# A change to a kernel

A Trainium2 kernel in raw Bass. Each change is traced through the code before it is run; then its result is given, and at the end why.

## The inputs

From the reference program:

~~~python
D_MODEL = 1024
BATCH = 1
SEQ = 256
DEPTH = 2
GROUP_WIDTH = D_MODEL // 4
HEAD_DIM = 64
N_FOX_HEADS = GROUP_WIDTH // HEAD_DIM
N_DIL_HEADS = GROUP_WIDTH // HEAD_DIM
N_DIFF_HEADS = GROUP_WIDTH // HEAD_DIM
DIFF_HALF = HEAD_DIM // 2
S5_CH = 16
S5_GROUPS = GROUP_WIDTH // S5_CH
S5_STATE = 64
BLOCK = 128
DIL_PAIRS = ((128, 1), (512, 4), (2048, 16))
REL_BUCKETS = 32
REL_MAX_EXACT = REL_BUCKETS // 2
REL_MAX_DIST = 2048
N_KEYS = 128
N_EXPERTS = N_KEYS * N_KEYS
PEER_HEADS = 8
PEER_TOPK = 16
PEER_QDIM = 256
PEER_CHUNK = 128
RMS_EPS = 1e-6
SPLIT_SIZES = [GROUP_WIDTH, GROUP_WIDTH, GROUP_WIDTH, N_FOX_HEADS,
               GROUP_WIDTH, GROUP_WIDTH, GROUP_WIDTH,
               GROUP_WIDTH, GROUP_WIDTH, GROUP_WIDTH,
               GROUP_WIDTH]
SPLIT_POINTS = [int(v) for v in np.cumsum(SPLIT_SIZES)[:-1]]
IN_WIDTH = int(sum(SPLIT_SIZES))
kernel_name = "hybrid_fox_dilated_diff_s5_peer"
~~~

The reference program's inputs, by name, type and shape:

~~~text
x: float32 [1, 256, 1024]
w_in: float32 [2, 1024, 2564]
b_forget: float32 [2, 4]
w_out: float32 [2, 1024, 1024]
norm_mix: float32 [2, 1024]
norm_ffn: float32 [2, 1024]
fox_q_norm: float32 [2, 64]
fox_k_norm: float32 [2, 64]
dil_q_norm: float32 [2, 64]
dil_k_norm: float32 [2, 64]
diff_q_norm: float32 [2, 32]
diff_k_norm: float32 [2, 32]
diff_lambda: float32 [2, 4, 32]
diff_out_norm: float32 [2, 64]
rel_bias: float32 [32, 8]
s5_a_re: float32 [2, 16, 64]
s5_a_im: float32 [2, 16, 64]
s5_log_dt: float32 [2, 16]
s5_b_re: float32 [2, 16, 64, 16]
s5_b_im: float32 [2, 16, 64, 16]
s5_c_re: float32 [2, 16, 16, 64]
s5_c_im: float32 [2, 16, 16, 64]
s5_d: float32 [2, 16, 16]
s5_glu_w: float32 [2, 256, 256]
s5_glu_b: float32 [2, 256]
peer_wq: float32 [2, 1024, 2048]
peer_keys: float32 [2, 8, 2, 128, 128]
peer_u: float32 [2, 16384, 1024]
peer_v: float32 [2, 16384, 1024]
~~~

## The kernel

This version passes the check below. Parts that the changes do not touch are left out, as marked.

~~~python
import math
from contextlib import ExitStack
import numpy as np
import concourse.bass as bass
from concourse import mybir
ALU = mybir.AluOpType
ACT = mybir.ActivationFunctionType
AX = mybir.AxisListType.X
F32 = mybir.dt.float32
U32 = mybir.dt.uint32
P = 128
D = 1024
SEQ = 256
NB = SEQ // P
DEPTH = 2
KC = D // P
GW = D // 4
HD = 64
NH = GW // HD
DH = HD // 2
# ... lines 21 to 25 left out
PH, TOPK = 8, 16
HP = 2 * PH
SLOTS = PH * TOPK
# ... lines 29 to 31 left out
HELD = 2 * RING_G
# ... lines 33 to 37 left out
IN_SPLIT = [GW, GW, GW, NH, GW, GW, GW, GW, GW, GW, GW]
IN_ORDER = [7, 10, 8, 9, 1, 2, 0, 3, 5, 6, 4]
IN_W = sum(IN_SPLIT)
SU, FF = 3 * GW, 4 * GW
ZQ_W = FF + NH
KV_W = IN_W - ZQ_W
KEYS, VALS = 0, 3 * GW
BANK_CUTS = [0, 512, 1024, 1536, 1796, 2308, IN_W]
FIRST_CUTS = (0, 1024, 1796, IN_W)
WIN_SLOTS = 3
WIN_AT = 2560
GROUPS = (2, 2, 0, 1)
# ... lines 50 to 55 stand in the diff
R_BF = 384
R_LAM = 388
R_LC = 516
R_SD = 520
R_GB = 776
R_W = 1032
C_ID, C_GAIN = 0, 128
C_REST = C_GAIN + 2 * DEPTH * KC
C_TRI, C_ONE, C_MASK, C_TAU = C_REST, C_REST + 128, C_REST + 256, C_REST + 384
# ... lines 65 to 70 left out
S_CI = S_CR + GW
S_W = S_CI + GW
# ... lines 73 to 95 left out
def plan_steps():
    project = [[f"project {k}", f"project {k + 1}"] for k in range(0, KC, 2)]
    start = [["rows 0", "square 0"], ["mean 0", "project 0", "project 1"], ["project 2"], ["project 3", "project 4"],
             ["project 5"], ["row", "project 6", "project 7", "z"]]
    middle = [["s5 in", "lam", "qk sums"],
              ["bu", "qk scale 0"],
              ["keys 0", "turn back 0"],
              ["logits 0", "softmax 0", "turn back 1"],
              ["logits 2", "differ 0", "scan 0"],
              ["weights 0", "keys 1", "softmax 1", "scan 1"],
              ["heads 0", "logits 4", "differ 1", "qk scale 1"],
              ["weights 1", "logits 5", "softmax 2", "turn on 0"],
              ["keys 2", "weights 2", "heads 1", "inverse 2", "turn on 1"],
              ["heads 2", "logits 6", "co sums"],
              ["logits 7", "y 0", "softmax 3", "co scale"],
              ["weights 3", "y 1", "s5 out", "inverse 3"],
              ["heads 3", "gate rows"],
              ["glu", "mixed rows 0"],
              ["out 0", "gated"],
              ["mixed rows 1", "out 1"],
              ["out 2"],
              ["out 3"],
              ["rows 1", "square 1", "gain"],
              ["query 0", "mean 1"]]
    search = [["score 0", "query 1", "best 0"], ["score 1", "query 2", "best 1"], ["score 2", "pairs 0"],
              ["query 3", "ids 0"], ["score 3", "best 2"], ["best 3"]]
    spread = [["pairs 1"], [], ["ids 1"], [], ["pairs 2"], [], [], ["ids 2"], [], [], ["pairs 3"], [], [], ["ids 3"]]
    tail = [["pairs 1"], ["ids 1"], ["pairs 2"], ["ids 2"], ["pairs 3"], ["ids 3"]]
# ... lines 124 to 133 left out
    first = [["steps 0", "rows 0", "lines", "square 0", "phases 0", "sines 0", "mean 0", "tables 0"],
             ["columns 0", "columns 1", "columns 2", "columns 3", "z 0"],
             ["columns 4", "s5 in", "qk sums 1", "turned 0", "row", "columns 5", "bu", "qk scale 2", "lam"],
             ["keys 0", "columns 6", "columns 7", "turn back 0", "turn back 1", "z 1", "next square"],
             ["logits 0", "softmax 0", "next rows"],
             ["logits 2", "differ 0", "qk sums 2", "next mean", "scan 0"],
# ... lines 140 to 154 stand in the diff
             ["project 0", "project 1", "project 2", "pairs 1", "ids 1"],
             ["project 3", "project 4", "project 5", "pairs 2"],
             ["row", "project 6", "project 7", "ids 2", "z"]]
    behind = {13: ["pairs 3"], 14: ["ids 3"]}
    late = {18: ["steps 1", "phases 1"], 19: ["angles 0"], 20: ["angles 1", "angles 2"], 21: ["angles 3", "angles 4"],
            22: ["sines 1"], 23: ["tables 1"]}
    later = {1: ["blocks 1"], 6: ["turned 1"]}
    for n in range(PASSES):
        if n == 0:
            own = [[name for name in names if name.split()[0] in ("best", "pairs", "ids")] for names in inner]
            mixing = [[name for name in names if name.split()[0] not in ("best", "pairs", "ids")] for names in inner] + middle + search
# ... lines 166 to 169 left out
        for i in range(HALVES):
# ... lines 171 to 180 left out
            if n == 0 and i == 0:
                do(["query 3", "score 3"], n)
            if i == 0:
                plan.append(("rows of v", n, i))
# ... lines 185 to 192 left out
            if i:
                plan.append(("rows of v", n, i))
    plan.append(("gathered", PASSES - 1, 0))
    return plan
def trunk(nc, x_in, w_in, w_out, row_in, gain_ffn, s5_in, glu_w, peer_wq, keys_t, table_uv,
          rel_bias, const_in, bucket_in, out):
    ctx = ExitStack()
    with ctx:
# ... lines 201 to 205 left out
        W = sb("W", [P, 16384])
        x = sb("x", [P, NB, D])
        h = sb("h", [P, NB, D])
        hT = sb("hT", [P, KC, P])
        zkv = sb("zkv", [P, NB, KV_W])
        bias = sb("bias", [P, 2 * NH, SEQ])
# ... lines 212 to 218 left out
        ids = sb("ids", [P, NB, SLOTS], U32)
# ... lines 220 to 222 left out
        weights = sb("weights", [P, HELD])
# ... lines 224 to 226 left out
        wout_halves = [W[:, c0:c0 + 4096].rearrange("p (k n) -> p k n", k=KC // 2) for c0 in (8192, 4096)]
        wq_first = W[:, 12288:16384].rearrange("p (k n) -> p k n", k=KC)
        wq_slots = [W[:, 2560 + 4096 * i:6656 + 4096 * i].rearrange("p (k n) -> p k n", k=KC) for i in range(2)]
        ring_u, ring_v = ring[:, :, 0:D], ring[:, :, D:2 * D]
        pool = ring[:, :, :].rearrange("p a d -> p (a d)")
        wq_early = pool[:, 16384:20480].rearrange("p (k n) -> p k n", k=KC)
# ... lines 233 to 236 left out
        first_at = [t.rearrange("p (k n) -> p k n", k=KC) for t in (
            W[:, 8192:16384], pool[:, 0:KC * (FIRST_CUTS[2] - FIRST_CUTS[1])],
            pool[:, 8192:8192 + KC * (FIRST_CUTS[3] - FIRST_CUTS[2])])]
        T = W[:, 0:8192]
        ident, tri = cst[:, C_ID:C_ID + P], cst[:, C_TRI:C_TRI + P]
# ... lines 242 to 245 left out
        mixed = h
        def zq_of(n):
            return h[:, n % NB, :]
        def by(ap, n):
            return ap.rearrange("p (n k) -> p n k", k=n)
        cosT, sinT = by(s5t[:, 0:1024], P), by(s5t[:, 1024:2048], P)
        bT = by(s5t[:, 2048:2560], P)
        cR, cI = s5t[:, 2560:2816], s5t[:, 2816:3072]
        pbuf = by(T[:, 0:1024], SEQ)
        um = by(T[:, 0:1024], P)
        pT = by(T[:, 1024:2048], P)
        qm = T[:, 2048:3072]
        kT = T[:, 3072:3584].rearrange("p (i k) -> p i k", k=SEQ)
        ybuf, sbuf, gT = T[:, 3584:3840], T[:, 3840:4096], T[:, 1024:1280]
        s5a, s5b, s5c, s5d = [by(T[:, 4096 + 1024 * i:5120 + 1024 * i], P) for i in range(4)]
        sq = T[:, 4096:5632].rearrange("p (a n) -> p a n", a=2)
        sq_first = pool[:, 14336:14848].rearrange("p (a n) -> p a n", a=2)
        gain_f, gain_rows = T[0:1, 1024:2048], T[:, 1024:2048]
        co_sq, skip = T[:, 7168:7424], T[:, 7424:7680]
        v16, i16f, best = by(T[:, 0:256], TOPK), by(T[:, 256:512], TOPK), by(T[:, 512:640], TOPK)
        posf, idf = T[:, 640:768], [T[:, 768:896], T[:, 896:1024]]
        i16, pos = by(T[:, 1024:1280].bitcast(U32), TOPK), by(T[:, 1280:1408].bitcast(U32), TOPK)
        posd = T[:, 1408:1536].bitcast(U32)
        cand = by(T[:, 1536:2048], 2 * P)
        hit = T[:, 2048:2560].rearrange("p (n k a) -> p n k a", k=TOPK, a=TOPK)
        v16_kept, i16_kept = by(last_keys[:, 0:64], TOPK), by(last_keys[:, 64:128].bitcast(U32), TOPK)
        late_cand = by(W[:, 10752:11264], 2 * P)
        late_hit = W[:, 11264:11776].rearrange("p (n k a) -> p n k a", k=TOPK, a=TOPK)
        late_best, late_pos = by(W[:, 11776:11808], TOPK), by(W[:, 11808:11840].bitcast(U32), TOPK)
        late_posd, late_posf, late_i16f = W[:, 11840:11872].bitcast(U32), W[:, 11872:11904], by(W[:, 11904:11968], TOPK)
        late_idf = [W[:, 11968:12000], W[:, 12000:12032]]
        kts, z_f = by(key_rows[:, :], NK), small[:, 412:416]
        qts, sc2 = by(W[:, 10752:11776], P), by(W[:, 11776:12288], NK)
        next_hT = diag
        mix_rstd, ffn_rstd = [small[:, 8 + b:9 + b] for b in range(NB)], [small[:, 408 + b:409 + b] for b in range(NB)]
        def gain_cols(n, i):
            c0 = C_GAIN + (2 * (n // NB) + i) * KC
            return cst[:, c0:c0 + KC]
        ps = ctx.enter_context(nc.psum_tensor("ps", [P, 8, 512], F32))
# ... lines 285 to 296 left out
        first_in = [sem(f"first_in{k}") for k in range(KC)]
# ... lines 298 to 305 left out
        chunk_used, z_ps, z_dve, z_act = sem("chunk_used"), sem("z_ps"), sem("z_dve"), sem("z_act")
# ... lines 307 to 312 left out
        pT_ps, pT_ready, o_ps, o_used = sem("pT_ps"), sem("pT_ready"), sem("o_ps"), sem("o_used")
        co_inv, co_rstd, co_ready = sem("co_inv"), sem("co_rstd"), sem("co_ready")
        uT_ps, um_ready, bu_ps, bu_used = sem("uT_ps"), sem("um_ready"), sem("bu_ps"), sem("bu_used")
        s5_state, y_ps, y_ready, g_ready = sem("s5_state"), sem("y_ps"), sem("y_ready"), sem("g_ready")
        gT_ps, gT_ready, glu_ps, glu_sum, glu_sig, mixed_ready = (
            sem("gT_ps"), sem("gT_ready"), sem("glu_ps"), sem("glu_sum"), sem("glu_sig"), sem("mixed_ready"))
        gain_ps, mT_ps, mT_dve, mT_act, wo_ps, x_ready = sem("gain_ps"), sem("mT_ps"), sem("mT_dve"), sem("mT_act"), sem("wo_ps"), sem("x_ready")
# ... lines 320 to 325 left out
        def o_at(g):
            return ps[:, 3, 0:256] if g == 1 else ps[:, 7, 256:512]
# ... lines 328 to 335 left out
        s5p = T[:, 7168:7168 + S_W]
        s5_ab = [s5p[:, 0:S_BR], s5_rates[:, :]]
        s5_b = [s5p[:, S_BR:S_CR], W[:, 10252:10508]]
        angs = [by(T[:, 1024:2048], P), sinT]
        turn_counts = [by(T[:, 2048:3072], P), cosT]
        bsc = [T[:, 6144:7168], W[:, 10752:11776]]
        def glu_at(n):
            c0 = 7168 if n == 0 else 2048
            return (T if n else pool)[:, c0:c0 + 2 * GW].rearrange("p (k n) -> p k n", k=2)
        def heads_of(i):
            return slice(i - 4, i - 3) if i >= 4 else slice(2 * i, 2 * i + 2)
        def searched(n, i):
            return {4: 1, 5: 2, 1: 3, 2: 4, 3: 5}[i] if n == 0 else 4 * n + i + 2
        def added(m):
            return m // HALVES < PASSES - 1 and ADD_FIRST <= m % HALVES <= ADD_LAST
        adds_by = [0]
        for m in range(HALVES * PASSES):
            adds_by.append(adds_by[-1] + added(m))
        def by_pe(m):
            return RING_G * m - adds_by[m]
        def own_slots(m):
            return RING_G - added(m)
        def parts_done(m):
# ... lines 359 to 364 stand in the diff
            return 6 * n + 1 + (bank + 2 * (n == 1)) % 6
        def z_counts(n, group):
            return (3 * n + 3, 4 * n + 4) if group is None else (3 * n + (1, 3, 3)[group], 4 * n + (1, 2, 4)[group])
        QK_HEADS = ((0, 16), (8, 16), (0, 4), (4, 8))
# ... lines 369 to 372 left out
        def _(sp):
            x_rows = x_in.rearrange("(b p) d -> p b d", p=P)
# ... lines 375 to 378 left out
            def load_columns(group, rows, k):
                c0, c1 = FIRST_CUTS[group:group + 2]
                src = w_in[0, :, c0:c1].rearrange("(k p) n -> p k n", p=P)
                sp.dma_start(first_at[group][:, rows, :], src[:, rows, :]).then_inc(first_in[k], 16)
# ... lines 383 to 388 left out
            sp.dma_start(row[:, :], row_in[0].partition_broadcast(P)).then_inc(row_load, 16)
# ... lines 390 to 394 left out
            def load_chunk(n, k):
                slot = k % WIN_SLOTS
                w = FIRST_CUTS[2] if n == 1 else IN_W
                sp.dma_start(win[:, slot, 0:w], w_in[n // NB, k * P:(k + 1) * P, 0:w]).then_inc(win_in[slot], 16)
            for n in range(PASSES):
                layer, b = n // NB, n % NB
                if n:
# ... lines 402 to 407 left out
                    if b == 0:
                        sp.wait_ge(mixed_ready, n)
                        sp.dma_start(row[:, :], row_in[layer].partition_broadcast(P)).then_inc(row_load, 16)
                    for k in range(WIN_SLOTS, KC):
                        sp.wait_ge(chunk_used, (KC - 1) * (n - 1) + k - WIN_SLOTS + 1)
# ... lines 413 to 418 left out
                wout_rows = w_out[layer].rearrange("(h k p) n -> h p k n", h=2, p=P)
# ... lines 420 to 429 left out
                    sp.wait_ge(logit_ps, 4 * n + 4)
                sp.dma_start(glu_at(n), glu_w[layer].rearrange("(k p) n -> p k n", p=P)).then_inc(glu_load, 16)
                sp.wait_ge(y_ready, n + 1)
                if n == NB - 1:
                    sp.dma_start(s5t[:, 2560:3072], s5_in[1][:, S_CR:S_W]).then_inc(s5_load, 16)
                sp.dma_start(wout_halves[1], wout_rows[1]).then_inc(wout_low_load, 16)
                sp.wait_ge(glu_ps, n + 1)
                if n:
                    sp.dma_start(gain_f, gain_ffn[layer:layer + 1, :]).then_inc(ffn_load, 16)
                else:
                    sp.dma_start(gain_rows, gain_ffn[0].partition_broadcast(P)).then_inc(ffn_load, 16)
                if b == 0:
                    if n:
                        sp.wait_ge(sc_ps, 4 * n)
# ... lines 444 to 456 left out
            sp.dma_start(out[P:2 * P, 512:D], x[:, 1, 512:D]).then_inc(out_stored, 16)
            sp.wait_ge(out_stored, 16 * (NB + 1))
        @block.scalar
        def _(a):
# ... lines 461 to 467 left out
            def lines_out(n, i):
                a.wait_ge(lines_ps, 1)
                a.activation(line_sb, ps[0:2 * NH, 0, :], ACT.Copy).then_inc(lines_copied, 1)
            def sines(_, n):
                a.wait_ge(s5_ang, 2 * n + 2)
                a.activation(cosT, angs[n], ACT.Sin, scale=0.5).then_inc(s5_sin, 1)
                a.wait_ge(s5_sin, 2 * n + 1)
                a.activation(sinT, angs[n], ACT.Sin).then_inc(s5_sin, 1)
            def turned(_, n):
                if n:
                    a.wait_ge(s5_bt_ps, n + 1)
                    a.activation(s5t[:, 2048:2560], ps[:, 3, :], ACT.Copy).then_inc(s5_tabled, 1)
            def square(n, i):
# ... lines 481 to 492 left out
                a.activation(T[:, 0:D] if i else h[:, b, :], x[:, b, :], ACT.Square, accum_out=small[:, 0:1]).then_inc(sumsq, 1)
            def mean(n, i):
# ... lines 495 to 500 left out
            def next_rows(n, i):
                a.wait_ge(next_ps, 1)
                for k in range(4, KC):
                    a.activation(next_hT[:, k, :], ps[:, 1, (k - 4) * P:(k - 3) * P], ACT.Copy,
                                 scale=gain_cols(n, 0)[:, k:k + 1]).then_inc(next_act, 1)
            def next_z(n, i):
                z_out(n + 1, 2)
            def rows(n, i):
# ... lines 509 to 511 left out
                for k in range(4, KC):
                    a.activation(hT[:, k, :], ps[:, 3 + 2 * i, (k - 4) * P:(k - 3) * P], ACT.Copy,
                                 scale=gain_cols(n, i)[:, k:k + 1]).then_inc(rows_act, 1)
# ... lines 515 to 518 left out
            def z_out(n, i):
# ... lines 520 to 522 left out
                for bank, dst in ((1, kv[:, :, 512:768]), (2, kv[:, :, 0:256]), (4, kv[:, :, 256:512]), (5, zq_of(n)[:, 256:512])):
# ... lines 524 to 527 left out
                    a.activation(dst, src if bank == 5 else by(src, 256), ACT.Copy, scale=mix_rstd[b]).then_inc(z_act, 1)
            def s5_inputs(n, i):
# ... lines 530 to 535 left out
                for j in range(4):
                    a.activation(u2[:, :, j, :], by(ps[:, 2, 0:256], P), ACT.Copy, scale=hm4[:, j:j + 1]).then_inc(um_ready, 1)
            def keys(n, g):
# ... lines 539 to 542 left out
                tq = by(ps[:, Q_BANK[g], 0:256], P)
                hm, c = (hm2, 2) if g else (hm4, 4)
                q4 = qm[:, 0:256 * c].rearrange("p (i c t) -> p i c t", i=2, c=c)
                for j in range(c):
                    a.activation(q4[:, :, j, :], tq, ACT.Copy, scale=hm[:, j:j + 1]).then_inc(keys_ready, 1)
                a.activation(kT[:, :, 0:nk], ps[:, K_BANK[g], 0:2 * nk].rearrange("p (i k) -> p i k", k=nk), ACT.Copy)\
                    .then_inc(keys_ready, 1)
            def qk_sums(n, i):
                if i in (0, 2):
                    a.wait_ge(f_bias, n + 1)
                    step(a.activation(small[:, 56:60], small[:, 48:52], ACT.Abs))
                    step(a.activation(small[:, 56:60], small[:, 56:60], ACT.Exp, scale=-1.0))
# ... lines 555 to 559 left out
            def softmax(n, g):
# ... lines 561 to 569 left out
            def head_weights(n, g):
                tiles = (2 if g < 2 else 4) * (n % NB + 1)
                a.wait_ge(pT_ps, 4 * n + g + 1)
                if 4 * n + g:
                    a.wait_ge(o_ps, 4 * n + g)
                for c in range(0, tiles, 4):
                    m = min(4, tiles - c)
                    ins = a.activation(pT[:, c:c + m, :], by(ps[:, 4 + c // 4, 0:m * P], P), ACT.Copy)
# ... lines 578 to 581 left out
            def co_sums(n, i):
                a.wait_ge(co_inv, n + 1)
                a.activation(small[:, 196:200], small[:, 192:196], ACT.Sqrt).then_inc(co_rstd, 1)
            def s5_output(n, i):
                a.wait_ge(y_ready, n + 1)
                a.activation(ybuf, ybuf, ACT.Gelu_apprx_tanh).then_inc(g_ready, 1)
            def gate_rows(n, i):
                a.wait_ge(gT_ps, n + 1)
                a.wait_ge(o_ps, 4 * n + 4)
                a.activation(gT, ps[:, 6, 0:256], ACT.Copy).then_inc(gT_ready, 1)
            def glu_out(n, i):
# ... lines 593 to 601 stand in the diff
                    a.activation(qts[:, 0:2, :], by(ps[:, 6, 0:256], P), ACT.Copy).then_inc(head_qT, 1)
                    return
                if i == 5:
                    a.wait_ge(qT_ps, 1)
                    a.activation(qts[:, 2:4, :], by(ps[:, 6, 256:512], P), ACT.Copy).then_inc(qT_ready, 1)
                    return
                a.wait_ge(qT_ps, 4 * n + i + 1)
                a.activation(qts[:, 4 * (i % 2):4 * (i % 2) + 4, :], by(ps[:, 6 + i % 2, :], P), ACT.Copy).then_inc(qT_ready, 1)
            def find_ids(n, i):
                heads = heads_of(i)
                part = gates[:, n % NB, TOPK * heads.start:TOPK * heads.stop]
                a.wait_ge(best_sub, searched(n, i))
                a.wait_ge(rstd, norms(n, 1) + 1)
                a.activation(part, part, ACT.Exp, scale=ffn_rstd[n % NB]).then_inc(gate_exp, 1)
            def h_out(n, i):
                a.wait_ge(h_ready, n + 1)
                a.wait_ge(qT_ready, 4 * n + 4)
                a.activation(ps[:, 6:8, :].rearrange("p c n -> p (c n)"), h[:, n % NB, :], ACT.Copy).then_inc(h_in_ps, 1)
            def take_dots(n, i):
# ... lines 621 to 626 left out
                a.activation(acts[:, g * RING_G:(g + 1) * RING_G], dots[:, g * RING_G:(g + 1) * RING_G],
                             ACT.Gelu_apprx_tanh, scale=ffn_rstd[n % NB]).then_inc(gelu_done, 1)
            def take_dot(n, k):
# ... lines 630 to 632 left out
                a.activation(acts[:, s:s + 1], dots[:, s:s + 1], ACT.Gelu_apprx_tanh, scale=ffn_rstd[n % NB]).then_inc(gelu_done, 1)
            def weigh_one(n, k):
# ... lines 635 to 637 left out
                a.activation(diag[:, s, :], ident, ACT.Copy, scale=weights[:, s:s + 1]).then_inc(diag_ready, 1)
            def weigh(n, i):
# ... lines 640 to 645 left out
                for s in range(g * RING_G, g * RING_G + own_slots(m)):
                    a.activation(diag[:, s, :], ident, ACT.Copy, scale=weights[:, s:s + 1]).then_inc(diag_ready, 1)
# ... lines 648 to 653 left out
        def _(v):
# ... lines 655 to 734 left out
            def mean(n, i):
# ... lines 736 to 741 left out
            def rows(n, i):
# ... lines 743 to 751 left out
            def gain(n, i):
# ... lines 753 to 780 left out
            def z_out(n, i):
                b = n % NB
                v.wait_ge(rstd, norms(n, 0) + 1)
                for bank, c0, c1, dst in ((0, 0, 512, zq_of(n)[:, 512:1024]), (3, 0, GW, zq_of(n)[:, 0:GW]), (3, GW, GW + NH, z_f)):
# ... lines 785 to 787 left out
                    v.tensor_scalar(dst, ps[:, z_bank(n, bank), c0:c1], mix_rstd[b], None, ALU.mult).then_inc(z_dve, 1)
            def qk_sums(n, i):
# ... lines 790 to 796 left out
                c0, c1 = ((0, 768), (512, 768), (0, 256), (256, 512))[i]
# ... lines 798 to 810 left out
            def qk_scale(n, i):
# ... lines 812 to 821 left out
                for k, g in (((0, 2), (1, 0)), ((2, 1),), ((0, 2),), ((1, 0),))[i]:
                    w, r0 = width[g], gains[g]
                    heads = GW // w
# ... lines 825 to 832 left out
                    for zz, gg in pair:
                        v.tensor_tensor(zz, zz, bc(gg, 1, heads), ALU.mult).then_inc(qk_ready, 1)
# ... lines 835 to 869 left out
            def softmax(n, g):
                nk = P * (n % NB + 1)
                v.wait_ge(logit_ps, 4 * n + g + 1)
                lg = by(ps[:, 2:4, :].rearrange("p c n -> p (c n)")[:, 0:4 * nk], nk)
                step(v.reduce_max(small[:, 76:80], lg, AX))
                v.tensor_scalar(small[:, 72:76], small[:, 76:80], -1.0, None, ALU.mult).then_inc(logit_max, 1)
            def inverse(n, g):
# ... lines 877 to 891 left out
                                            in1=pbuf[:, 1, 0:nk], op0=ALU.mult, op1=ALU.add))
                v.scalar_tensor_tensor(out=pbuf[:, 2, 0:nk], in0=pbuf[:, 2, 0:nk], scalar=inv[:, 2:3],
                                       in1=pbuf[:, 3, 0:nk], op0=ALU.mult, op1=ALU.add).then_inc(p_ready, 1)
            def heads(n, g):
# ... lines 896 to 916 stand in the diff
                step(v.tensor_tensor(skip, zq_of(n)[:, SU:SU + GW], row[:, R_SD:R_SD + GW], ALU.mult))
                v.wait_ge(y_ps, n + 1)
                v.tensor_tensor(ybuf, skip, ps[:, 6, 0:256], ALU.add).then_inc(y_ready, 1)
            def glu_out(n, i):
                v.wait_ge(glu_ps, n + 1)
                v.tensor_tensor(sbuf, ps[:, 6, 0:256], row[:, R_GB:R_GB + GW], ALU.add).then_inc(glu_sum, 1)
            def gated(n, i):
# ... lines 924 to 934 stand in the diff
            def quick(n, i):
                scores = [ps[:, 2, k * NK:(k + 1) * NK] for k in range(2)]
                sums = cand[:, 0, 0:64]
                slots, hits = slice(0, 8), hit[:, 0, 0:8, 0:8]
# ... lines 939 to 944 left out
                step(v.tensor_tensor(by(sums, 8), bc(v16[:, 0, 0:8], 2, 8), bc(v16[:, 1, 0:8], 1, 8), ALU.add))
                step(v.max(best[:, 0, 0:8], sums))
                step.free(v.tensor_copy(i16f[:, 0:2, 0:8], i16[:, 0:2, 0:8]))
                step(v.max_index(pos[:, 0, 0:8], best[:, 0, 0:8], sums))
# ... lines 949 to 960 left out
                v.tensor_copy(ids[:, 0, slots], idf[0][:, slots]).then_inc(quick_ready, 1)
                v.wait_ge(quick_ready, 1)
            def best_scores(n, i):
                heads, q = heads_of(i), i % 4 if i < 4 else 0
# ... lines 965 to 969 left out
                k0 = 12 if (n, i) == (0, 3) else 0
                top, at = (v16_kept, i16_kept) if k0 else (v16, i16)
                four = [(k, ps[:, bank, (k - 4 * q) * NK:(k - 4 * q + 1) * NK], sc2[:, k - 4 * q, :])
                        for k in range(2 * heads.start, 2 * heads.stop)]
                if i != 4:
                    for k, sc, _ in four:
                        step.free(v.max(top[:, k - k0, 0:8], sc))
                    step.join()
                for k, sc, rest in four:
                    if i != 4:
                        step.free(v.max_index(at[:, k - k0, 0:8], top[:, k - k0, 0:8], sc))
# ... lines 981 to 989 left out
                v.max_index(at[:, k - k0, 8:16], top[:, k - k0, 8:16], rest).then_inc(sc_used, 1)
# ... lines 991 to 993 left out
            def pairs(n, i):
                heads = heads_of(i)
                h0 = 6 if (n, i) == (0, 3) else 0
                top, best, pos, cand = (v16_kept, late_best, late_pos, late_cand) if h0 else found
# ... lines 998 to 1016 left out
            def find_ids(n, i):
                b, heads = n % NB, heads_of(i)
                part, keys, count = slice(TOPK * heads.start, TOPK * heads.stop), slice(2 * heads.start, 2 * heads.stop), heads.stop - heads.start
                late = (n, i) == (0, 3)
                i16, i16f, pos, posd, posf, idf, hit, best = (i16_kept, late_i16f, late_pos, late_posd, late_posf, late_idf, late_hit, late_best) if late else decoded
                own = slice(0, TOPK * count) if late else part
                if late:
                    heads, keys = slice(0, count), slice(0, 2 * count)
# ... lines 1025 to 1027 left out
                v.tensor_tensor(g3, best[:, heads, :], bc(best[:, heads, 0], 2, TOPK), ALU.subtract).then_inc(best_sub, 1)
# ... lines 1029 to 1045 left out
                v.tensor_copy(ids[:, b, rest], idf[0][:, own if late else rest]).then_inc(ids_ready, 1)
# ... lines 1047 to 1086 left out
            def weigh_one(n, k):
# ... lines 1088 to 1090 left out
                v.tensor_tensor(weights[:, s:s + 1], acts[:, s:s + 1], gates[:, n % NB, k:k + 1], ALU.mult).then_inc(weights_done, 1)
            def gathered(n, i):
                b = n % NB
                if n == PASSES - 1:
# ... lines 1095 to 1097 left out
                    v.tensor_tensor(x[:, b, 512:D], x[:, b, 512:D], ps[:, 1, :], ALU.add).then_inc(x_done, 1)
# ... lines 1099 to 1110 left out
        def _(pe):
            pe.wait_ge(cst_in, 16)
            pe.wait_ge(x_load, 16)
            def rows(n, i):
                m, b = 2 * n + i, n % NB
                if i:
                    pe.wait_ge(x_ready, n + 1)
                    pe.wait_ge(mT_act, 2 * n + 2)
# ... lines 1119 to 1143 left out
            def first_columns(n, i):
# ... lines 1145 to 1157 left out
                for k in range(2 * part, 2 * part + 2):
                    for bank in range(2 * group, 2 * group + 2):
                        c0, c1 = BANK_CUTS[bank:bank + 2]
# ... lines 1161 to 1172 left out
            def next_columns(n, i):
# ... lines 1174 to 1176 left out
                for bank in (4, 5):
                    c0, c1 = BANK_CUTS[bank:bank + 2]
# ... lines 1179 to 1183 left out
            def project(n, k):
# ... lines 1185 to 1191 left out
                for i in range(4 if n == 1 else 6):
                    c0, c1 = BANK_CUTS[i:i + 2]
# ... lines 1194 to 1213 left out
            def keys(n, k):
# ... lines 1215 to 1220 left out
                if k == 2:
                    pe.wait_ge(keys_ready, KEYS_DONE[2] * n + KEYS_DONE[1])
                    pe.wait_ge(o_used, 4 * n + 1)
                for i in range(2):
                    for s in range(b + 1):
                        c0 = KEYS + GW * g + i * P
# ... lines 1227 to 1231 left out
            def logits(n, j):
# ... lines 1233 to 1245 left out
                elif g == 3:
                    pe.wait_ge(o_used, 4 * n + 2)
# ... lines 1248 to 1268 left out
            def head_weights(n, g):
# ... lines 1270 to 1281 left out
                for i in range(2 if g < 2 else 4):
                    for s in range(b + 1):
                        src = pbuf[:, 2 * i if g < 2 else i, s * P:(s + 1) * P]
                        mm = pe.transpose(ps[:, 4 + t // 4, (t % 4) * P:(t % 4 + 1) * P], src, ident)
                        t += 1
                mm.then_inc(pT_ps, 1)
            def heads(n, g):
# ... lines 1289 to 1292 left out
                elif g == 1:
                    pe.wait_ge(p_exp, 16 * n + 12)
                else:
                    pe.wait_ge(o_used, 4 * n + 2 * g - 3)
                    pe.wait_ge(keys_ready, KEYS_DONE[2] * n + KEYS_DONE[2])
                v0 = VALS + (2 * GW, 2 * GW + P, 0, GW)[g]
                for i in range(2 if g < 2 else 4):
                    for s in range(b + 1):
                        mm = pe.matmul(o_at(g)[:, i * HD:(i + 1) * HD], pT[:, i * (b + 1) + s, :],
                                       zkv[:, s, v0 + i * HD:v0 + (i + 1) * HD], start=(s == 0), stop=(s == b))
                mm.then_inc(o_ps, 1)
# ... lines 1304 to 1313 left out
            def gate_rows(n, i):
                pe.wait_ge(g_ready, n + 1)
                for j in range(2):
                    mm = pe.transpose(ps[:, 6, j * P:(j + 1) * P], ybuf[:, j * P:(j + 1) * P], ident)
                mm.then_inc(gT_ps, 1)
            def glu_out(n, i):
                pe.wait_ge(gT_ready, n + 1)
                pe.wait_ge(glu_load, 16 * (n + 1))
                for j in range(2):
# ... lines 1323 to 1351 stand in the diff
                if q == 0:
                    pe.wait_ge(rows_dve, 2 * n + 2)
                    pe.wait_ge(rows_act, 4 * (2 * n + 2))
                elif q >= 2:
                    pe.wait_ge(qT_ready, 4 * n + q - 1)
                if q == 0:
                    pe.wait_ge(wq_first_in, 16 * (n // NB + 1))
                elif q == 2:
                    pe.wait_ge(wq_in[0], 16 * (n + 1))
                elif n == 0 and q == 1:
# ... lines 1362 to 1364 left out
                for i in part:
                    for k in range(KC):
                        mm = pe.matmul(ps[:, 6 + q % 2, i * P:(i + 1) * P], wq_at(n, q)[:, k, i * P:(i + 1) * P], hT[:, k, :],
                                       start=(k == 0), stop=(k == KC - 1))
                mm.then_inc(qT_ps if part[-1] == 3 else head_q_ps, 1)
            def score(n, q):
# ... lines 1371 to 1415 left out
        def _(gp):
# ... lines 1417 to 1422 left out
            for n in range(PASSES):
                b = n % NB
                for i in range(HALVES):
# ... lines 1426 to 1434 left out
                    for k in range(RING_G * i, RING_G * (i + 1)):
# ... lines 1436 to 1448 left out
                        gp.indirect_dma_start(ring[:, t % RING, :], None, table_uv,
                                              bass.IndirectOffsetOnAxis(ap=ids[:, b, k:k + 1], axis=0)).then_inc(pair_in[t % RING], 16)
# ... lines 1451 to 1467 left out
def bucket_constants():
    dist = 255 - np.arange(512)
    n = np.maximum(dist, 0)
    nf = np.maximum(n, MAX_EXACT).astype(np.float32)
    large = MAX_EXACT + (np.log(nf / np.float32(MAX_EXACT)) / math.log(MAX_DIST / MAX_EXACT)
                         * (BUCKETS - MAX_EXACT)).astype(np.int32)
    bucket = np.where(n < MAX_EXACT, n, np.minimum(large, BUCKETS - 1))
    c = np.zeros((BUCKETS + 2, 512), np.float32)
    c[bucket, np.arange(512)] = 1.0
    count = (dist <= 128).astype(int) + (dist % 4 == 0) + (dist % 16 == 0)
    seen = (dist >= 0) & (count > 0)
    c[BUCKETS] = np.where(seen, np.log(np.maximum(count, 1)), NEG)
    c[BUCKETS + 1] = np.where(dist >= 0, 0.0, NEG)
    return c
def mask_rows():
    c = np.zeros((2, 2 * NH), np.float32)
    c[0, :NH] = c[1, NH:] = 1.0
    return c
def layer_constants():
    c = np.zeros((DEPTH, 4), np.float32)
# ... lines 1488 to 1491 left out
def kernel(x, w_in, b_forget, w_out, norm_mix, norm_ffn, fox_q_norm, fox_k_norm, dil_q_norm, dil_k_norm,
# ... lines 1493 to 1496 left out
    L = DEPTH
    rows = np.concatenate([np.asarray(t).reshape(L, -1) for t in (
        fox_q_norm, fox_k_norm, dil_q_norm, dil_k_norm, diff_q_norm, diff_k_norm, diff_out_norm, b_forget,
        diff_lambda, layer_constants(), s5_d, s5_glu_b)], axis=1)
    def by_state(t):
        t = np.asarray(t)
        t = t.reshape((L, NJ, 2, S5_N) + t.shape[3:])
        t = np.moveaxis(t, 1, 3)
        return t.reshape((L, P, -1))
    def c_blocks(t):
        t = np.asarray(t)
        o = np.zeros((L, 2, S5_N, NJ, 2, S5_C), t.dtype)
        for g in range(2):
            o[:, g, :, :, g, :] = t.reshape(L, NJ, 2, S5_C, S5_N)[:, :, g].transpose(0, 3, 1, 2)
        return o.reshape(L, P, GW)
    parts = np.split(np.asarray(w_in), np.cumsum(IN_SPLIT)[:-1], axis=2)
    w_in = np.concatenate([parts[i] for i in IN_ORDER], axis=2)
    dt = np.repeat(np.asarray(s5_log_dt)[:, :, None], S5_N, axis=2)
    s5 = np.concatenate([by_state(s5_a_re), by_state(s5_a_im), by_state(dt), by_state(s5_b_re), by_state(s5_b_im),
# ... lines 1516 to 1522 stand in the diff
    }
    arrays = {k: np.ascontiguousarray(v) for k, v in arrays.items()}
    nc = bacc.Bacc("TRN2", target_bir_lowering=False, num_devices=1, dynamic_dma_scratch_size=4096)
    args = {k: nc.dram_tensor(k, v.shape, mybir.dt.from_np(v.dtype), kind="ExternalInput").ap() for k, v in arrays.items()}
    out = nc.dram_tensor("out", (SEQ, D), F32, kind="ExternalOutput").ap()
    trunk(nc, **args, out=out)
    r = run_bass_kernel_spmd(nc, [arrays], core_ids=[0])
    return r.results[0]["out"].reshape(1, SEQ, D)
~~~

## The check

Each version is built for the chip and then run in the instruction-level simulator with its race detector on. The run must end, and the outputs must be finite and agree with the reference within bounds. A version can fail by a data race, a semaphore race, a deadlock, NaN or inf, wrong values, a read of memory that it has not written, or a refusal by the build. The simulator fills memory that was never written with NaN and refuses most reads of bytes that still belong to an earlier tile. The race detector takes semaphore waits and drains, with what follows from them, as order. Queue order serves between TensorE's matmuls and transposes, except in the row-tile case below; on another engine it does not order a compute instruction's write after an earlier compute instruction's read, whatever the distance. It also counts as data races, when nothing orders them, two engines on one PSUM bank and 32-partition quadrant, reads included; two matmuls from different row tiles of one tiling mode into one bank and quadrant; and two Pool instructions in which different Q7 cores both read or both write the same 16 partitions, the cores being counted from each operand's start partition. A wait on an engine's compute instruction covers its earlier compute instructions. Most reads of SBUF or PSUM bytes last written under another tensor's name are refused, padding included.

## Change 1, to the kernel above

~~~diff
--- before.py
+++ after.py
@@ -50,6 +50,7 @@
 KEY_GROUPS = (2, 0, 1)
 KEYS_DONE = (5, 8, 11)
 OUT_CUTS = (0, 2, 4, 6, KC)
+FIRST_OUT_CUTS = (0, 2, 3, 4, 6, KC)
 R_FQ, R_FK, R_DQ, R_DK = 0, 64, 128, 192
 R_CQ, R_CK = 256, 288
 R_CO = 320
@@ -140,15 +141,13 @@
              ["columns 8", "weights 0", "softmax 1", "qk scale 3", "scan 1"],
              ["columns 9", "heads 0", "columns 10", "keys 1", "columns 11", "differ 1", "z 2", "qk sums 3"],
              ["weights 1", "logits 4", "logits 5", "next columns 0", "next columns 1", "qk scale 1", "softmax 2", "turn on 0"],
-             ["keys 2", "next columns 2", "weights 2", "heads 1", "next columns 3", "inverse 2"],
-             ["heads 2", "turn on 1", "logits 6", "co sums"],
-             ["logits 7", "y 0", "next columns 4", "softmax 3", "co scale"],
-             ["weights 3", "y 1", "next columns 5", "s5 out", "inverse 3"],
-             ["heads 3", "gate rows"],
-             ["glu", "mixed rows 0"],
-             ["out 0", "gated", "mixed rows 1", "out 1", "out 2", "out 3"],
-             ["next columns 6", "rows 1", "next columns 7", "next z", "square 1", "gain", "query 4", "mean 1", "score 4"],
-             ["quick 0", "best 4", "pairs 4", "query 5", "score 5", "query 1", "score 1", "ids 4", "query 2", "score 2", "best 5", "pairs 5",]]
+             ["keys 2", "weights 2", "heads 1", "logits 6", "inverse 2"],
+             ["co sums", "turn on 1", "heads 2", "logits 7", "next columns 2", "next columns 3", "y 0", "y 1"],
+             ["softmax 3", "co scale", "s5 out", "mixed rows 2", "weights 3", "gate rows", "out 0", "inverse 3"],
+             ["glu", "heads 3", "out 1", "gated", "mixed rows 0", "mixed rows 1", "out 2", "out 3", "out 4"],
+             ["next columns 4", "rows 1", "next columns 5", "square 1", "gain", "query 4", "mean 1", "score 4",
+              "next columns 6", "next columns 7", "next z"],
+             ["quick 0", "best 4", "pairs 4", "query 5", "score 5", "query 1", "score 1", "ids 4", "query 2", "score 2", "best 5", "pairs 5"]]
     for names in first:
         do(names, 0)
     inner = [["ids 5", "best 1"], ["rows 0", "best 2"], ["best 3"],
@@ -359,6 +358,10 @@
             return m + 1 + (RING_G - 1) * max(m + 1 - SINGLE, 0)
         def z_bank(n, bank):
             return (2, 3, 0, 1, 0, 1)[bank] if n == 0 or n == 1 and bank >= 4 else 2 + bank
+        def mixed_bank(n, i):
+            return (4, 7, 5)[i] if n == 0 else 5
+        def mixed_count(n, i):
+            return (2, 3, 1)[i] if n == 0 else 2 * n + i + 2
         def norms(n, i):
             return {(0, 1): 2, (1, 0): 1}.get((n, i), 2 * n + i)
         def z_count(n, bank):
@@ -593,9 +596,11 @@
                 a.wait_ge(glu_sum, n + 1)
                 a.activation(sbuf, sbuf, ACT.Sigmoid).then_inc(glu_sig, 1)
             def mixed_rows(n, i):
-                a.wait_ge(mT_ps, 2 * n + i + 1)
-                k = 4 + 2 * i
-                a.activation(hT[:, k:k + 2, :], by(ps[:, 5, i * 256:i * 256 + 256], P), ACT.Copy).then_inc(mT_act, 1)
+                if i == 2:
+                    return
+                a.wait_ge(mT_ps, mixed_count(n, i))
+                k, c0 = 4 + 2 * i, i * 256 if n else 0
+                a.activation(hT[:, k:k + 2, :], by(ps[:, mixed_bank(n, i), c0:c0 + 256], P), ACT.Copy).then_inc(mT_act, 1)
             def query(n, i):
                 if i == 4:
                     a.wait_ge(head_q_ps, 1)
@@ -896,21 +901,21 @@
                 b = n % NB
                 v.wait_ge(o_ps, 4 * n + g + 1)
                 if g >= 2:
-                    c0 = (g - 2) * GW
+                    c0 = 2 * (g - 2) * GW
                     v.tensor_tensor(by(mixed[:, b, c0:c0 + GW], HD), by(o_at(g), HD),
                                     bc(small[:, 76 + 4 * g:80 + 4 * g], 2, HD), ALU.mult).then_inc(o_used, 1)
                 else:
-                    v.tensor_copy(mixed[:, b, 2 * GW + g * P:2 * GW + (g + 1) * P], o_at(g)[:, 0:P]).then_inc(o_used, 1)
+                    v.tensor_copy(mixed[:, b, GW + g * P:GW + (g + 1) * P], o_at(g)[:, 0:P]).then_inc(o_used, 1)
             def co_sums(n, i):
                 v.wait_ge(o_used, 4 * n + 2)
-                co = mixed[:, n % NB, 2 * GW:3 * GW]
+                co = mixed[:, n % NB, GW:2 * GW]
                 step(v.tensor_tensor(co_sq, co, co, ALU.mult))
                 step(v.reduce_sum(small[:, 192:196], by(co_sq, HD), AX))
                 step(v.tensor_scalar(small[:, 192:196], small[:, 192:196], 1.0 / HD, EPS, ALU.mult, ALU.add))
                 v.reciprocal(small[:, 192:196], small[:, 192:196]).then_inc(co_inv, 1)
             def co_scale(n, i):
                 v.wait_ge(co_rstd, n + 1)
-                co = by(mixed[:, n % NB, 2 * GW:3 * GW], HD)
+                co = by(mixed[:, n % NB, GW:2 * GW], HD)
                 step(v.tensor_tensor(co, co, bc(small[:, 196:200], 2, HD), ALU.mult))
                 v.tensor_tensor(co, co, bc(row[:, R_CO:R_CO + HD], 1, NH), ALU.mult).then_inc(co_ready, 1)
             def s5_output(n, i):
@@ -924,11 +929,11 @@
                 v.wait_ge(glu_sig, n + 1)
                 v.tensor_tensor(mixed[:, n % NB, 3 * GW:4 * GW], ybuf, sbuf, ALU.mult).then_inc(mixed_ready, 1)
             def mixed_rows(n, i):
-                if i == 0:
-                    v.wait_ge(mT_ps, 2 * n + 1)
-                    v.tensor_copy(hT[:, 0:4, :], by(ps[:, 4, :], P)).then_inc(mT_dve, 1)
+                if i == (0 if n else 2):
+                    v.wait_ge(mT_ps, mixed_count(n, i))
+                    v.tensor_copy(hT[:, 0:4, :], by(ps[:, 4 if n else 5, :], P)).then_inc(mT_dve, 1)
             def out_rows(n, i):
-                if i == 3:
+                if i == (3 if n else 4):
                     b = n % NB
                     v.wait_ge(wo_ps, n + 1)
                     v.tensor_tensor(x[:, b, :], x[:, b, :], ps[:, 2:4, :].rearrange("p c n -> p (c n)"), ALU.add).then_inc(x_ready, 1)
@@ -1323,29 +1328,41 @@
                     mm = pe.matmul(ps[:, 6, 0:256], gT[:, j * P:(j + 1) * P], glu_at(n)[:, j, :], start=(j == 0), stop=(j == 1))
                 mm.then_inc(glu_ps, 1)
             def mixed_rows(n, i):
-                if i == 0:
+                if i == 2:
+                    pe.wait_ge(o_used, 4 * n + 3)
+                    pe.wait_ge(co_ready, n + 1)
+                elif i == 0:
                     pe.wait_ge(o_used, 4 * n + 4)
                     pe.wait_ge(co_ready, n + 1)
                     pe.wait_ge(pT_ready, 4 * n + 4)
                 else:
                     pe.wait_ge(mixed_ready, n + 1)
-                    pe.wait_ge(mT_act, 2 * n + 1)
-                for k in range(6 * i, 6 + 2 * i):
-                    mm = pe.transpose(ps[:, 4 + k // 4, (k % 4) * P:(k % 4 + 1) * P], mixed[:, n % NB, k * P:(k + 1) * P], ident)
+                    if n:
+                        pe.wait_ge(mT_act, 2 * n + 1)
+                if n:
+                    for k in range(6 * i, 6 + 2 * i):
+                        mm = pe.transpose(ps[:, 4 + k // 4, (k % 4) * P:(k % 4 + 1) * P], mixed[:, n % NB, k * P:(k + 1) * P], ident)
+                else:
+                    k0 = (4, 6, 0)[i]
+                    for k in range(k0, 4 if i == 2 else k0 + 2):
+                        mm = pe.transpose(ps[:, mixed_bank(0, i), (k - k0) * P:(k - k0 + 1) * P], mixed[:, 0, k * P:(k + 1) * P], ident)
                 mm.then_inc(mT_ps, 1)
             def out_rows(n, i):
                 if i == 0:
                     pe.wait_ge(mT_dve, n + 1)
                     pe.wait_ge(wout_load, 16 * (n + 1))
                     pe.wait_ge(p_exp, 16 * n + 16)
-                pe.wait_ge(mT_act, 2 * n + 1 + i // 3)
-                if i == 2:
+                cuts = OUT_CUTS if n else FIRST_OUT_CUTS
+                last = len(cuts) - 2
+                if n or i >= last - 1:
+                    pe.wait_ge(mT_act, 2 * n + 1 + i // last)
+                if i == last - 1:
                     pe.wait_ge(wout_low_load, 16 * (n + 1))
-                for k in range(OUT_CUTS[i], OUT_CUTS[i + 1]):
+                for k in range(cuts[i], cuts[i + 1]):
                     half = wout_halves[k // 4]
                     for c in range(2):
                         mm = pe.matmul(ps[:, 2 + c, :], hT[:, k, :], half[:, k % 4, c * 512:(c + 1) * 512], start=(k == 0), stop=(k == KC - 1))
-                if i == 3:
+                if i == last:
                     mm.then_inc(wo_ps, 1)
             def query(n, q):
                 part, q = (range(4), q) if q < 4 else (range(2 * q - 8, 2 * q - 6), 0)
@@ -1516,7 +1533,7 @@
                          c_blocks(s5_c_re), c_blocks(s5_c_im)], axis=2)
     keys = np.asarray(peer_keys).reshape(L, HP, NK, P).transpose(0, 3, 1, 2)
     arrays = {
-        "x_in": np.asarray(x).reshape(SEQ, D), "w_in": w_in, "w_out": w_out, "row_in": rows,
+        "x_in": np.asarray(x).reshape(SEQ, D), "w_in": w_in, "w_out": np.asarray(w_out).reshape(L, 4, GW, D)[:, [0, 2, 1, 3]].reshape(L, D, D), "row_in": rows,
         "gain_ffn": norm_ffn, "s5_in": s5, "glu_w": s5_glu_w, "peer_wq": peer_wq,
         "keys_t": keys, "table_uv": np.concatenate([np.asarray(peer_u).reshape(L * NE, D), np.asarray(peer_v).reshape(L * NE, D)], axis=1),
         "rel_bias": np.concatenate([np.asarray(rel_bias), mask_rows()]), "const_in": shape_constants(norm_mix, norm_ffn), "bucket_in": bucket_constants(),
~~~

### Trace

1. Diff in order.
 - `FIRST_OUT_CUTS` cuts pass 0's output product into five calls.
 - The `first` plan is reordered. It now has `keys 2 … logits 6`, `co sums, turn on 1, heads 2, logits 7, … y 0, y 1`, `softmax 3, co scale, s5 out, mixed rows 2, weights 3, gate rows, out 0, inverse 3`, then `glu, heads 3, out 1, gated, mixed rows 0, mixed rows 1, out 2..4`.
 - `mixed_bank` gives banks 4, 7, 5 in pass 0, and `mixed_count` gives `mT_ps` counts 2, 3, 1.
 - Scalar `mixed_rows` skips i == 2 and uses the new banks.
 - Vector `heads` moves g 0/1 to columns GW..2GW of `mixed` and g 3 to 2GW..3GW. `co_sums` and `co_scale` follow.
 - Vector `mixed_rows` copies blocks 0..3 at i == 2 from bank 5 in pass 0, and `out_rows` adds at i == 4.
 - PE `mixed_rows` and `out_rows` take new waits, blocks and cuts.
 - The host permutes w_out's row groups by [0, 2, 1, 3].

2. Host permutation. Old `mixed` columns were g 2, g 3, the pair g 0/1, and s5. New ones are g 2, the pair, g 3, s5. The permutation puts old row groups 0, 2, 1, 3 in that order, and the shape returns to (L, D, D). The product agrees for every pass.

3. Counts of `mT_ps` in pass 0. PE issues call 2, then 0, then 1, reaching 1, 2, 3. The readers wait 1 (Vector, i == 2), 2 (Scalar, i == 0) and 3 (Scalar, i == 1), which matches. In pass 1, PE reaches 4 and 5, and `2 * n + i + 2` gives 4 and 5. Old pass 0 made two increments and the new one makes three, so the offset of one is right.

4. Blocks in pass 0. Call 2 has k0 = 0, k 0..3, in bank 5, 512 columns. Call 0 has k 4, 5 in bank 4, and call 1 has k 6, 7 in bank 7. The Scalar copies go to hT 4:6 and 6:8. The cuts 0,2,3,4,6,8 cover all eight blocks. With `last` = 4, i = 3 waits `mT_act` 1 and `wout_low_load`, and i = 4 waits `mT_act` 2. Half 1 is first used at k = 4, which is i = 3. These indices hold.

5. Does call 2 wait for its columns? It reads `mixed` 0:512, which is g 2 and the pair. `o_used` 3 covers heads 0, 1, 2, and `co_ready` covers the scaling. Vector reaches `co sums`, `heads 2`, `softmax 3` and `co scale` before that. `softmax 3` needs `logit_ps` 4, raised by PE's `logits 7`, which stands before `mixed rows 2`. No cycle arises here.

6. What do the moved columns overlay? `mixed = h`, and `zq_of(n)` returns `h[:, n % NB, :]`, so they are the same bytes. Bank 5 holds w_in columns 2308:2564, the last entry of IN_ORDER, part 4, the dilated query. Scalar `z_out` writes it with `(5, zq_of(n)[:, 256:512])`. Heads g 0 now writes 256:384.

7. When is that query used? Its group is 1. `qk_sums` i == 3 takes `(256, 512)`, `qk scale 1` handles group 1, and `keys 2` is `KEY_GROUPS` entry 1. In the pass 0 plan, `heads 0` stands before `z 2`, `qk sums 3`, `qk scale 1` and `keys 2`. So either Scalar's `z 2` overwrites the result of head group 0, or the result damages the query.

8. Are the two writes ordered in pass 0? Vector's heads 0 waits `o_ps` 1 and increments `o_used`. The printed part of `z_out` shows no wait on `o_used`, but lines 520-522 and 524-527 are left out, as are most waits of PE `keys` and the columns. A write-write race is likely but not shown. In later passes `middle` also puts `heads 0` before `qk scale 1` and `keys 2`, so the query's first half is replaced by attention output there. This is a fault of values at least.

9. Next, the moved `glu` and `heads 3`. The PE queue in pass 0 is now `… heads 2, logits 7, …, y 1, mixed rows 2, weights 3, gate rows, out 0, glu, heads 3`. PE `gate_rows` waits `g_ready` 1. Scalar's `s5 out` stands before `weights 3` on its own queue and needs only `y_ready` 1. PE raises `gT_ps` to 1.

10. PE `glu_out` begins with `pe.wait_ge(gT_ready, n + 1)`, value 1. The only printed increment is Scalar's `a.activation(gT, ps[:, 6, 0:256], ACT.Copy).then_inc(gT_ready, 1)`. Directly before it stands `a.wait_ge(o_ps, 4 * n + 4)`, value 4 in pass 0. The diff does not touch that line.

11. Who raises `o_ps` to 4? PE `heads` ends with `mm.then_inc(o_ps, 1)`, once per call. Heads 0, 1, 2 give 3 before `glu`. The fourth is `heads 3`, which follows `glu` in the same list. In the old plan `["heads 3", "gate rows"], ["glu", …]` it came first, so the wait could be met.

12. Can the PE queue pass over the wait? The Trainium skill's TensorE page allows only LDWEIGHTS to be pulled ahead of matmuls, and matmuls stay in program order. A sequencer wait on `gT_ready` blocks the later `heads 3` matmuls. PE waits for Scalar and Scalar waits for PE: a closed cycle. The Scalar wait guards `gT = T[:, 1024:1280]`, which overlays `pT`, so it is not idle.

13. Could another `o_ps` increment supply the fourth count? `pe.wait_ge(o_ps …)` users show four per pass (`4 * n + g + 1`), and Vector's `heads` uses the same numbering. The passing order met exactly 4 after `heads 3`. No spare increment exists.

14. Remaining places. Vector's `gated` needs `glu_sig`, which needs `glu_ps` behind the cycle, so it stalls as well. The SP queue stops at `glu_ps`. Later passes keep `heads 3` before `glu` through `middle`, so only pass 0 has the cycle.

15. Weighing. The cycle between PE `glu` and Scalar `gate rows` in pass 0 is closed by printed lines and holds on every schedule. The overlay of `heads 0` on the dilated query is a second fault. It comes earlier in time, but as a race it depends on unseen waits, and as wrong values it would need the run to end. The forecast is a hang, with a race report from the overlay the main alternative.

Verdict before the run: it deadlocks (chance of passing: 2 in 100).

### Result

The version failed with a data race.

~~~text
RaceCondition: Single-core race (core 0)
WRITE(h) without proper synchronization with prior op WRITE(h) which is DVE instruction #116, but this WRITE is only synchronized with DVE instructions through #107.
Prior Instruction I-2150 : DVE TensorCopy wait:S[o_ps]>=1 out=[dt.float32@h_set+256:[[2048, 128], [1, 128]]] in=[dt.float32@ps_set+3840:[[4096, 128], [1, 128]]]  update:S[o_used]++1
Current Instruction I-271 : ACT Activation wait:S[z_ps]>=6 out=[dt.float32@h_set+256:[[2048, 128], [1, 256]]] in=[dt.float32@ps_set+512:[[4096, 128], [1, 256]], 0, dt.float32@small_set+8:[[416, 128], [1, 1]], 0] func=ActivationFunctionType.Copy  update:S[z_act]++1
~~~

## Trying a fix

Steps 6 to 8 found it: DVE #116, the TensorCopy on `o_ps` 1, and ACT's `z_ps` 6 copy both write at `h_set+256`; DVE is covered only through #107. The patch restores columns and reorders transposes. It also opens the cycle of steps 10 to 12.

~~~diff
--- before.py
+++ after.py
@@ -145,5 +145,5 @@
              ["co sums", "turn on 1", "heads 2", "logits 7", "next columns 2", "next columns 3", "y 0", "y 1"],
              ["softmax 3", "co scale", "s5 out", "mixed rows 2", "weights 3", "gate rows", "out 0", "inverse 3"],
-             ["glu", "heads 3", "out 1", "gated", "mixed rows 0", "mixed rows 1", "out 2", "out 3", "out 4"],
+             ["heads 3", "glu", "out 1", "gated", "mixed rows 0", "mixed rows 1", "out 2", "out 3", "out 4"],
              ["next columns 4", "rows 1", "next columns 5", "square 1", "gain", "query 4", "mean 1", "score 4",
               "next columns 6", "next columns 7", "next z"],
@@ -363,4 +363,7 @@
         def mixed_count(n, i):
             return (2, 3, 1)[i] if n == 0 else 2 * n + i + 2
+        def mixed_block(n, k):
+            c = (0, 1, 4, 5, 2, 3, 6, 7)[k]
+            return mixed[:, n % NB, c * P:(c + 1) * P]
         def norms(n, i):
             return {(0, 1): 2, (1, 0): 1}.get((n, i), 2 * n + i)
@@ -902,12 +905,12 @@
                 v.wait_ge(o_ps, 4 * n + g + 1)
                 if g >= 2:
-                    c0 = 2 * (g - 2) * GW
+                    c0 = (g - 2) * GW
                     v.tensor_tensor(by(mixed[:, b, c0:c0 + GW], HD), by(o_at(g), HD),
                                     bc(small[:, 76 + 4 * g:80 + 4 * g], 2, HD), ALU.mult).then_inc(o_used, 1)
                 else:
-                    v.tensor_copy(mixed[:, b, GW + g * P:GW + (g + 1) * P], o_at(g)[:, 0:P]).then_inc(o_used, 1)
+                    v.tensor_copy(mixed[:, b, 2 * GW + g * P:2 * GW + (g + 1) * P], o_at(g)[:, 0:P]).then_inc(o_used, 1)
             def co_sums(n, i):
                 v.wait_ge(o_used, 4 * n + 2)
-                co = mixed[:, n % NB, GW:2 * GW]
+                co = mixed[:, n % NB, 2 * GW:3 * GW]
                 step(v.tensor_tensor(co_sq, co, co, ALU.mult))
                 step(v.reduce_sum(small[:, 192:196], by(co_sq, HD), AX))
@@ -916,5 +919,5 @@
             def co_scale(n, i):
                 v.wait_ge(co_rstd, n + 1)
-                co = by(mixed[:, n % NB, GW:2 * GW], HD)
+                co = by(mixed[:, n % NB, 2 * GW:3 * GW], HD)
                 step(v.tensor_tensor(co, co, bc(small[:, 196:200], 2, HD), ALU.mult))
                 v.tensor_tensor(co, co, bc(row[:, R_CO:R_CO + HD], 1, NH), ALU.mult).then_inc(co_ready, 1)
@@ -1342,9 +1345,9 @@
                 if n:
                     for k in range(6 * i, 6 + 2 * i):
-                        mm = pe.transpose(ps[:, 4 + k // 4, (k % 4) * P:(k % 4 + 1) * P], mixed[:, n % NB, k * P:(k + 1) * P], ident)
+                        mm = pe.transpose(ps[:, 4 + k // 4, (k % 4) * P:(k % 4 + 1) * P], mixed_block(n, k), ident)
                 else:
                     k0 = (4, 6, 0)[i]
                     for k in range(k0, 4 if i == 2 else k0 + 2):
-                        mm = pe.transpose(ps[:, mixed_bank(0, i), (k - k0) * P:(k - k0 + 1) * P], mixed[:, 0, k * P:(k + 1) * P], ident)
+                        mm = pe.transpose(ps[:, mixed_bank(0, i), (k - k0) * P:(k - k0 + 1) * P], mixed_block(0, k), ident)
                 mm.then_inc(mT_ps, 1)
             def out_rows(n, i):
~~~

Attention results again overlay only spent queries, and `mixed_block` delivers g 2, the pair, g 3 and s5 in the order of the permuted `w_out`. With `heads 3` before `glu`, `o_ps` reaches 4 and the gain load after `glu_ps` cannot overwrite `pT` early. The early product and new banks stay. The risk is a left-out wait counted for the old plan, such as those around `next columns`, bank 5 or the `w_out` load. Chance of passing: 70 in 100.

The patched version passed the check.

The run confirms that the patch as a whole passes the check; the patched version was not run on a chip. It cures the race: the writes no longer share columns, and no wait was added. The second fault was never run by itself, so the plan hunk is not proven necessary. That hunk gives up one part of the change, pass 0's `glu` ahead of `heads 3`; the early output product and the new banks stay.

## Why change 1 failed

The check asks for semaphore order between writes of two engines to the same bytes. `z_ps` reports PE's work, and PE's `heads 0` can be finished while Vector's copy of it is not. Ordering these two writes alone would not help, since the result written first is still needed when the second lands on it.

Before the change the pair's output went to `2 * GW + g * P`, columns that Vector itself fills and whose query `keys 0` uses first. The architecture page calls unsynchronised access to one memory by parallel engines a real hazard, so a chip could lose data too.

The trace in hindsight. Step 15 went wrong. Steps 6 to 8 had found the exact pair, yet it ranked the cycle first because the race "depends on unseen waits". It assumed that an omitted wait might order the writes. In the version before the change, `heads 0` and `heads 1` wrote 512:768 and Scalar's bank 5 copy wrote 256:512; of the `heads` calls only `heads 3`, far later in the plan, wrote 256:512 too. That copy had no reason to wait for `o_used`, and no diff hunk adds such a wait. The plan has `heads 0` before `z 2`, both long before `glu`, so the collision is met first.

Step 13 misquotes its evidence: the printed `o_ps` waits are `a.wait_ge` and `v.wait_ge`, not PE's. Its count of four per pass stands.

The cycle of steps 10 to 12 follows from the code, though no run showed it. The patched version does not have it, because its plan puts `heads 3` before `glu` again.

To carry over. When an output is moved to other columns of a buffer that it shares with inputs, list who fills and who last reads those columns, and check the order in every pass. When ranking two faults, place each in the instruction plan: where both are sure to occur, the run reports the one that it meets first.
